# A change to a kernel

A Trainium2 kernel in Tile for eight cores. Each change is traced through the code before it is run; then its result is given, and at the end why.

## The inputs

From the reference program:

~~~python
D_MODEL = 1024
BATCH = 1
SEQ = 512
DEPTH = 1
GRID_W = 64
CTX_LEN = 256
CONV_DIM = D_MODEL
CONV_WIDTH = 31
MLSTM_HEADS = 4
MLSTM_DIM = 2 * D_MODEL
MLSTM_HEAD_DIM = MLSTM_DIM // MLSTM_HEADS
QK_CONV_WIDTH = 5
CHUNK = 128
D_FF = 4 * D_MODEL
N_MOD = 6
EPS = 1e-6
M_INIT = -1e30
IN_SIZES = (CONV_DIM, CONV_DIM, MLSTM_DIM, MLSTM_DIM, MLSTM_DIM, MLSTM_DIM, 4 * MLSTM_HEADS, D_MODEL, D_MODEL)
IN_DIM = sum(IN_SIZES)
IN_SPLITS = tuple(sum(IN_SIZES[:i + 1]) for i in range(len(IN_SIZES) - 1))
kernel_name = 'hybrid_conformer_mlstm_prefix_dit'
_first_inputs = setup_float32
_narrow_inputs = setup_float32
~~~

The reference program's inputs, by name, type and shape, before any split over the cores:

~~~text
x: bfloat16 [1, 512, 1024]
c: bfloat16 [1, 1024]
ctx: bfloat16 [1, 256, 1024]
c_ctx: bfloat16 [1024]
w_mod: bfloat16 [1, 1024, 6144]
b_mod: bfloat16 [1, 6144]
norm1_g: bfloat16 [1, 1024]
w_in: bfloat16 [1, 1024, 12304]
mlstm_gate_b: bfloat16 [1, 16]
qk_conv_w: bfloat16 [1, 5, 4096]
conv_dw_w: bfloat16 [1, 31, 1024]
conv_ln_g: bfloat16 [1, 1024]
conv_ln_b: bfloat16 [1, 1024]
w_conv_out: bfloat16 [1, 1024, 1024]
mlstm_norm_g: bfloat16 [1, 2048]
w_mlstm_out: bfloat16 [1, 2048, 1024]
w_out: bfloat16 [1, 1024, 1024]
norm2_g: bfloat16 [1, 1024]
w_ff1: bfloat16 [1, 1024, 4096]
w_ff2: bfloat16 [1, 4096, 1024]
final_g: bfloat16 [1024]
~~~

## The kernel

This version passes the check below.

~~~python
import concourse.bass as bass
from concourse import mybir
from concourse.libnrt import TRN2_NUM_CORES_PER_NODE as NODE
from concourse.libnrt import PhysicalAddress, get_dma_mask_from_physical, logical_to_physical_core_id
from concourse.replica_groups import get_hbm_peer
BF = mybir.dt.bfloat16
I32 = mybir.dt.int32
POOL = mybir.EngineType.Pool
F32 = mybir.dt.float32
ALU = mybir.AluOpType
ACTF = mybir.ActivationFunctionType
G8 = [list(range(8))]
NEG = -1.0e30
EPS = 1e-6
def input_shard_spec():
    return {
        "w_ff1": (None, None, ("core_a", "core_b", "hbm")),
        "w_ff2": (None, ("core_a", "core_b", "hbm"), None),
    }
def kernel(tc, ins, outs):
    nc = tc.nc
    pid = nc.partition_id()
    hd = pid // 2
    jh = pid % 2
    w_in = ins["w_in"][0, :, :]
    V, S, P = nc.vector, nc.scalar, nc.tensor
    def kview(ap):
        return ap.rearrange("(k p) n -> p k n", p=128)
    sb = tc.tile_pool(name="sb", bufs=1)
    psp = tc.tile_pool(name="ps", bufs=8, space=bass.MemoryType.PSUM)
    with sb as sb, psp as psp, tc.manual_schedule(engines={mybir.EngineType.PE, mybir.EngineType.DVE, mybir.EngineType.Activation, mybir.EngineType.SP, POOL}):
        uid = [0]
        def T(shape, dt=BF, name=None, tag=None):
            uid[0] += 1
            return sb.tile(shape, dt, name=f"{name or 't'}_{uid[0]}", tag=tag or name)
        def PS(shape, dt=F32):
            uid[0] += 1
            return psp.tile(shape, dt, name=f"ps_{uid[0]}", tag="ps")
        dma = nc.sync.dma_start
        def after(ins, on):
            tc.add_manual_dep(ins.ins, on.ins.name, mybir.DependencyInfo(mybir.DependencyClass.Sync, mybir.DependencyReason.DATA), reason="load behind exchange")
        def rsqrt_steps(dst, src, scale, shape, nm):
            v = T(shape, F32, nm + "_v")
            y = T(shape, F32, nm + "_y")
            a = T(shape, F32, nm + "_a")
            V.tensor_scalar(v[:], src, scale, EPS, ALU.mult, ALU.add)
            yield
            vi, yi = v[:].bitcast(I32), y[:].bitcast(I32)
            V.tensor_scalar(yi, vi, -0.5, float(0x5F3759DF), ALU.mult, ALU.add)
            for it in range(2):
                yield
                V.scalar_tensor_tensor(a[:], y[:], -0.5, y[:], ALU.mult, ALU.mult)
                yield
                V.tensor_tensor(a[:], a[:], v[:], ALU.mult)
                yield
                V.scalar_tensor_tensor(dst if it == 1 else y[:], a[:], 1.5, y[:], ALU.add, ALU.mult)
        def rsqrt(dst, src, scale):
            S.activation(dst, src, ACTF.Sqrt, scale=scale, bias=epst[:])
            V.reciprocal(dst, dst)
        def table(func):
            S.activation(warm[:], warm[:], func)
        adma = nc.scalar.dma_start
        rowsA = T([16, 128], BF, "rowsA")
        rowsN = T([16, 128], BF, "rowsN")
        dma(out=rowsA[0:8, :], in_=ins["c"][0, :].rearrange("(k p) -> k p", p=128))
        adma(out=rowsA[8:16, :], in_=ins["c_ctx"][:].rearrange("(k p) -> k p", p=128))
        adma(out=rowsN[0:8, :], in_=ins["norm1_g"][0, :].rearrange("(k p) -> k p", p=128))
        xall = T([128, 6, 1024], BF, "xall")
        xv = ins["x"][0, :, :].rearrange("(i p) n -> p i n", p=128)
        dma(out=xall[:, 2:4, :], in_=xv[:, 0:2, :])
        wm1 = T([128, 8, 256], BF, "wm1")
        dma(out=wm1[:], in_=kview(ins["w_mod"][0, :, bass.ds(pid * 256, 256)]))
        dma(out=rowsN[8:10, :], in_=ins["b_mod"][0, bass.ds(pid * 256, 256)].rearrange("(k p) -> k p", p=128))
        dma(out=xall[:, 4:6, :], in_=xv[:, 2:4, :])
        own = pid * 256
        peer = hd * 512 + (1 - jh) * 256
        wk = T([128, 8, 256], BF, "wk")
        dma(out=wk[:], in_=kview(w_in[:, bass.ds(own + 4096, 256)]))
        wg16 = T([128, 8, 16], BF, "wg16")
        dma(out=wg16[:], in_=kview(w_in[:, 10240:10256]))
        gb16 = T([128, 16], BF, "gb16")
        dma(out=gb16[:], in_=ins["mlstm_gate_b"][0:1, :].to_broadcast([128, 16]))
        rowsQ = T([15, 256], BF, "rowsQ")
        for r0, c0 in ((0, own + 2048), (5, own), (10, peer)):
            dma(out=rowsQ[r0:r0 + 5, :], in_=ins["qk_conv_w"][0, :, bass.ds(c0, 256)])
        ones_bf = T([128, 128], BF, "ones_bf")
        nc.gpsimd.memset(ones_bf[:], 1.0)
        idb = T([128, 128], BF, "idb")
        nc.gpsimd.affine_select(idb[:], ones_bf[:], [[-1, 128]], ALU.is_equal, 0.0, base=0, channel_multiplier=1)
        warm = T([128, 1], F32, "warm")
        V.memset(warm[:], 0.0)
        epst = T([128, 1], F32, "epst")
        V.memset(epst[:], EPS)
        S.activation(warm[:], warm[:], ACTF.Exp)
        rowsB = T([128, 128], BF, "rowsB")
        nc.gpsimd.memset(rowsB[:], 0.0)
        idf = T([128, 128], F32, "idf")
        jf = T([128, 128], F32, "jf")
        onesf = T([128, 128], F32, "onesf")
        triU = T([128, 128], F32, "triU")
        triL = T([128, 128], F32, "triL")
        V.memset(onesf[:], 1.0)
        nc.gpsimd.affine_select(idf[:], onesf[:], [[-1, 128]], ALU.is_equal, 0.0, base=0, channel_multiplier=1)
        LAT = 258
        hT = T([128, 8, 772], BF, "hT")
        V.memset(hT[:, :, 256:258], 0.0)
        V.memset(hT[:, :, 770:772], 0.0)
        kpre = T([128, 2, 774], BF, "kpre")
        V.memset(kpre[:], 0.0)
        zerosf = T([128, 896], BF, "zerosf", tag="D")
        V.memset(zerosf[:], 80.0)
        pwu = PS([128, 512])
        def spin(ps, n):
            for _ in range(n):
                P.matmul(ps, ones_bf[:], kpre[:, 0, 0:512], start=True, stop=True, skip_group_check=True)
        spin(pwu[:], 2)
        pA = PS([128, 16], BF)
        P.transpose(pA[:], rowsA[:], idb[0:16, 0:16])
        spin(pwu[:], 9)
        vc = T([128, 16], F32, "vc")
        V.tensor_copy(vc[:], pA[:])
        ct = T([128, 16], F32, "ct")
        S.activation(ct[:], vc[:], ACTF.Exp, scale=-1.0)
        table(ACTF.Sqrt)
        V.tensor_scalar(ct[:], ct[:], 1.0e30, 1.0, ALU.min, ALU.add)
        V.reciprocal(ct[:], ct[:])
        csil = T([128, 8, 2], BF, "csil")
        V.tensor_tensor(csil[:], ct[:].rearrange("p (v k) -> p k v", v=2), vc[:].rearrange("p (v k) -> p k v", v=2), ALU.mult)
        pA2 = PS([128, 10], BF)
        P.transpose(pA2[:], rowsN[0:10, :], idb[0:10, 0:10])
        pm1 = PS([128, 2, 2])
        for i in range(2):
            for k in range(8):
                P.matmul(pm1[:, i, :], wm1[:, k, i * 128:(i + 1) * 128], csil[:, k, :], start=(k == 0), stop=(k == 7))
        ss = T([128, 6], F32, "ss")
        rr = T([128, 6], F32, "rr")
        dgx = T([128, 6, 128], BF, "dgx")
        def square(i, on_dve):
            junk = T([128, 1024], BF, f"junk{i}", tag=("nM", "mb")[int(on_dve)])
            if on_dve:
                V.scalar_tensor_tensor(junk[:], xall[:, i, :], 1.0, xall[:, i, :], ALU.mult, ALU.mult, accum_out=ss[:, i:i + 1])
            else:
                S.activation(junk[:], xall[:, i, :], ACTF.Square, accum_out=ss[:, i:i + 1])
        def diag(b, n):
            rsqrt(rr[:, b:b + n], ss[:, b:b + n], 1.0 / 1024)
            for i in range(b, b + n):
                V.tensor_scalar(dgx[:, i, :], idb[:], rr[:, i:i + 1], None, ALU.mult)
        square(2, False)
        square(3, True)
        diag(2, 2)
        vA = T([128, 10], F32, "vA")
        V.tensor_copy(vA[:], pA2[:])
        m1s = T([128, 2, 2], F32, "m1s")
        V.tensor_tensor(m1s[:], pm1[:], vA[:, 8:10].unsqueeze(2).to_broadcast([128, 2, 2]), ALU.add)
        m1r = T([128, 8, 4], F32, "m1r")
        with tc.collective(replica_groups=G8, shared_outs=[m1r[:]], sems=1) as cc:
            (rs,) = cc.sems
            cc.remote_dma_broadcast_einops(m1r[:], m1s[:].rearrange("p a b -> p (a b)"), remote_sem=rs, repeat="R p f -> S p R f")
            cc.wait_inc(rs, 16, acquire=[m1r[:]])
        mod1 = cc.last_trigger
        wv = T([128, 8, 256], BF, "wv")
        after(dma(out=wv[:], in_=kview(w_in[:, bass.ds(own + 6144, 256)])), mod1)
        after(dma(out=xall[:, 0:2, :], in_=ins["ctx"][0, :, :].rearrange("(i p) n -> p i n", p=128)), mod1)
        wq = T([128, 8, 512], BF, "wq")
        after(dma(out=wq[:, :, 0:256], in_=kview(w_in[:, bass.ds(own + 2048, 256)])), mod1)
        after(dma(out=wq[:, :, 256:512], in_=kview(w_in[:, bass.ds(peer + 2048, 256)])), mod1)
        wm2 = T([128, 8, 512], BF, "wm2")
        after(dma(out=wm2[:], in_=kview(ins["w_mod"][0, :, bass.ds(2048 + pid * 512, 512)])), mod1)
        dma(out=rowsB[0:31, :], in_=ins["conv_dw_w"][0, :, bass.ds(pid * 128, 128)])
        for r0, nm in ((64, "norm2_g"), (72, "conv_ln_g"), (80, "conv_ln_b")):
            dma(out=rowsB[r0:r0 + 8, :], in_=ins[nm][0, :].rearrange("(k p) -> k p", p=128))
        dma(out=rowsB[88:96, :], in_=ins["final_g"][:].rearrange("(k p) -> k p", p=128))
        dma(out=rowsB[96:98, :], in_=ins["mlstm_norm_g"][0, bass.ds(own, 256)].rearrange("(k p) -> k p", p=128))
        dma(out=rowsB[98:100, :], in_=ins["mlstm_norm_g"][0, bass.ds(peer, 256)].rearrange("(k p) -> k p", p=128))
        dma(out=rowsB[100:104, :], in_=ins["b_mod"][0, bass.ds(2048 + pid * 512, 512)].rearrange("(k p) -> k p", p=128))
        w0 = T([128, 8, 128], BF, "w0")
        w1 = T([128, 8, 128], BF, "w1")
        w7 = T([128, 8, 128], BF, "w7")
        w8 = T([128, 8, 128], BF, "w8")
        wo = T([128, 8, 512], BF, "wo")
        for w_, c0 in ((w1, 1024), (w0, 0)):
            after(dma(out=w_[:], in_=kview(w_in[:, bass.ds(c0 + pid * 128, 128)])), mod1)
        late = []
        late.append(dma(out=wo[:, :, 0:256], in_=kview(w_in[:, bass.ds(own + 8192, 256)])))
        late.append(dma(out=wo[:, :, 256:512], in_=kview(w_in[:, bass.ds(peer + 8192, 256)])))
        for w_, c0 in ((w7, 10256), (w8, 11280)):
            late.append(dma(out=w_[:], in_=kview(w_in[:, bass.ds(c0 + pid * 128, 128)])))
        xo = T([64, 1024], BF, "xo")
        for j in range(2):
            late.append(dma(out=xo[j * 32:(j + 1) * 32, :], in_=ins["x"][0, bass.ds(pid * 32 + j * 256, 32), :]))
        wco = T([128, 8, 1024], BF, "wco")
        late.append(dma(out=wco[:], in_=kview(ins["w_conv_out"][0, :, :])))
        wmo = T([128, 4, 1024], BF, "wmo")
        for i, r0 in enumerate((own, peer)):
            late.append(dma(out=wmo[:, 2 * i:2 * i + 2, :], in_=kview(ins["w_mlstm_out"][0, bass.ds(r0, 256), :])))
        for d_ in late:
            after(d_, mod1)
        nc.gpsimd.affine_select(triU[:], onesf[:], [[1, 128]], ALU.is_ge, 0.0, base=0, channel_multiplier=-1)
        nc.gpsimd.affine_select(triL[:], onesf[:], [[-1, 128]], ALU.is_ge, 0.0, base=0, channel_multiplier=1)
        nc.gpsimd.affine_select(jf[:], onesf[:], [[1, 128]], ALU.is_equal, 0.0, base=-127, channel_multiplier=1)
        mA = m1r[:].rearrange("p r (i v) -> p (r i) v", v=2)
        gsc = T([128, 8, 2], F32, "gsc")
        shf = T([128, 8, 2], F32, "shf")
        def modulate(dst, src, k, v, on_dve):
            if on_dve:
                V.tensor_scalar(dst, src, gsc[:, k, v:v + 1], shf[:, k, v:v + 1], ALU.mult, ALU.add)
            else:
                S.activation(dst, src, ACTF.Identity, bias=shf[:, k, v:v + 1], scale=gsc[:, k, v:v + 1])
        square(4, False)
        square(5, True)
        diag(4, 2)
        V.scalar_tensor_tensor(gsc[:], mA[:, 8:16, :], 1.0, vA[:, 0:8].unsqueeze(2).to_broadcast([128, 8, 2]), ALU.add, ALU.mult)
        V.tensor_copy(shf[:], mA[:, 0:8, :])
        pts = [PS([128, 512]) for _ in range(8)]
        for b in range(2):
            for k in range(8):
                for q in (2 * b, 2 * b + 1):
                    P.matmul(pts[k][:, q * 128:(q + 1) * 128], xall[:, 2 + q, k * 128:(k + 1) * 128], dgx[:, 2 + q, :], start=True, stop=True, skip_group_check=True)
        for k in range(8):
            modulate(hT[:, k, LAT:LAT + 512], pts[k][:], k, 0, k % 2 == 0)
        def ctx_part():
            for kk in range(4):
                pt = PS([128, 2, 256])
                for k in (2 * kk, 2 * kk + 1):
                    for q in range(2):
                        P.matmul(pt[:, k % 2, q * 128:(q + 1) * 128], xall[:, q, k * 128:(k + 1) * 128], dgx[:, q, :], start=True, stop=True, skip_group_check=True)
                for k in (2 * kk, 2 * kk + 1):
                    modulate(hT[:, k, 0:256], pt[:, k % 2, :], k, 1, k % 2 == 1)
        def scol(st):
            return st * 128 if st < 2 else LAT + (st - 2) * 128
        def proj(ps, w, c0, rhs_of):
            for k in range(8):
                P.matmul(ps, w[:, k, c0:c0 + 128], rhs_of(k), start=(k == 0), stop=(k == 7))
        lat = lambda k: hT[:, k, LAT:LAT + 512]
        gt = {}
        def gates():
            gps = PS([128, 6, 16])
            for st in range(6):
                for k in range(8):
                    P.matmul(gps[:, st, :], hT[:, k, scol(st):scol(st) + 128], wg16[:, k, :], start=(k == 0), stop=(k == 7))
            gall = T([128, 6, 16], F32, "gall")
            V.tensor_tensor(gall[:], gps[:], gb16[:].unsqueeze(1).to_broadcast([128, 6, 16]), ALU.add)
            g4 = T([128, 4, 6], F32, "g4")
            V.tensor_copy(g4[:].rearrange("p g s -> p s g").unsqueeze(3), gall[:].rearrange("p s (g h) -> p s g h", h=4)[:, :, :, bass.ds(hd, 1)])
            gi = T([128, 2, 2, 6], F32, "gi")
            V.tensor_copy(gi[:, :, 0, :], g4[:, 0:2, :])
            V.tensor_copy(gi[:, :, 1, 0:2], g4[:, 2:4, 1::-1])
            V.tensor_copy(gi[:, :, 1, 2:6], g4[:, 2:4, 5:1:-1])
            icol, fcol = gi[:, 0, :, :], gi[:, 1, :, :]
            fab = T([128, 2, 6], F32, "fab")
            S.activation(fab[:], fcol, ACTF.Abs)
            S.activation(fab[:], fab[:], ACTF.Exp, scale=-1.0)
            S.activation(fab[:], fab[:], ACTF.Ln, bias=1.0)
            yield
            lf = T([128, 2, 6], F32, "lf")
            V.scalar_tensor_tensor(lf[:], fcol, 0.0, fab[:], ALU.min, ALU.subtract)
            ex = T([128, 2, 6], F32, "ex")
            V.memset(ex[:, :, 0:1], 0.0)
            for d in range(2):
                V.tensor_tensor_scan(ex[:, d, 1:6], onesf[:, 0:5], lf[:, d, 0:5], 0.0, ALU.mult, ALU.add)
            yield
            Fps = PS([128, 2, 6])
            for d in range(2):
                P.matmul(Fps[:, d, :], (triU, triL)[d][:], lf[:, d, :], start=True, stop=False)
                P.matmul(Fps[:, d, :], onesf[:], ex[:, d, :], start=False, stop=True)
            AF = T([128, 2, 2, 12], F32, "AF")
            V.memset(AF[:], 0.0)
            for d in range(2):
                V.tensor_tensor(AF[:, 0, d, 6 * d:6 * d + 6], icol[:, d, :], Fps[:, d, :], ALU.subtract)
                V.tensor_copy(AF[:, 1, d, 6 * d:6 * d + 6], Fps[:, d, :])
            yield
            r12 = T([12, 2, 128], F32, "r12")
            for kd in range(2):
                pr = PS([12, 128])
                P.matmul(pr[:], AF[:, kd, 0, :], idf[:], start=True, stop=False)
                P.matmul(pr[:], AF[:, kd, 1, :], jf[:], start=False, stop=True)
                V.tensor_copy(r12[:, kd, :], pr[:])
            sc12 = T([12, 128], F32, "sc12")
            V.tensor_tensor_scan(sc12[:], r12[:, 0, :], r12[:, 0, :], NEG, ALU.max, ALU.max)
            yield
            ptm = PS([1, 12])
            P.matmul(ptm[:], sc12[:, 127:128], idf[0:12, 0:12], start=True, stop=True)
            crf = T([1, 12], F32, "crf")
            negr = T([1, 5], F32, "negr")
            V.memset(negr[:], NEG)
            V.memset(crf[:], NEG)
            for d in range(2):
                V.tensor_tensor_scan(crf[:, 6 * d + 1:6 * d + 6], ptm[:, 6 * d:6 * d + 5], negr[:], NEG, ALU.max, ALU.max)
            yield
            pcr = PS([12, 1])
            P.matmul(pcr[:], crf[:], onesf[0:1, 0:1], start=True, stop=True)
            crc = T([12, 1], F32, "crc")
            V.tensor_copy(crc[:], pcr[:])
            Mr = T([12, 128], BF, "Mr")
            V.tensor_scalar(Mr[:], sc12[:], crc[:], -1.0, ALU.max, ALU.mult)
            m12 = T([12, 2, 128], F32, "m12")
            V.tensor_tensor(m12[:, 0, :], r12[:, 1, :], Mr[:], ALU.subtract)
            V.tensor_copy(m12[:, 1, :], m12[:, 0, ::-1])
            sel = T([12, 4, 128], BF, "sel")
            selc = T([12, 4], F32, "selc")
            for i in range(2):
                V.tensor_copy(selc[:, i:i + 1], idf[0:12, bass.ds(jh * 2 + (2 + i), 1)])
                V.tensor_copy(selc[:, 2 + i:3 + i], idf[0:12, bass.ds((11 - i) - jh * 2, 1)])
            V.tensor_copy(sel[:], selc[:].unsqueeze(2).to_broadcast([12, 4, 128]))
            yield
            nM = T([128, 2, 256], F32, "nM")
            pb = PS([128, 4, 128])
            for q in range(4):
                P.matmul(pb[:, q, :], sel[:, q, :], Mr[:], start=True, stop=True)
            V.tensor_copy(nM[:, 0, :], pb[:, 0:2, :].rearrange("p a b -> p (a b)"))
            for i in range(2):
                V.tensor_copy(nM[:, 1, i * 128:(i + 1) * 128], pb[:, 2 + i, ::-1])
            pmc = PS([128, 4])
            for d in range(2):
                P.matmul(pmc[:, 2 * d:2 * d + 2], m12[:, d, :], selc[:, 2 * d:2 * d + 2], start=True, stop=True)
            emr = T([128, 4], F32, "emr")
            S.activation(emr[:], pmc[:], ACTF.Exp, scale=-1.0)
            gt["emr"] = emr
            gt["W"] = []
            for d in range(2):
                yield
                D = T([128, 6, 256], F32, f"D{d}", tag=("D", "wm2")[d])
                W = T([128, 6, 256], BF, f"W{d}")
                for st in range(6):
                    pos = st if d == 0 else (1, 0, 5, 4, 3, 2)[st]
                    a_ = AF[:, 0, d, 6 * d + pos:6 * d + pos + 1]
                    if st < 2:
                        V.tensor_scalar(D[:, st, :], nM[:, d, :], a_, None, ALU.add)
                    else:
                        cap = capF if d == 0 else capB
                        V.scalar_tensor_tensor(D[:, st, :], nM[:, d, :], a_,
                                               cap[:, bass.ds(jh * 256 + (384 - 128 * (st - 2)), 256)], ALU.add, ALU.min)
                S.activation(W[:], D[:], ACTF.Exp)
                gt["W"].append(W)
            yield
        gg = gates()
        step = lambda: next(gg, None)
        kTo = T([128, 2, 768], BF, "kTo")
        kTp = T([128, 2, 768], BF, "kTp")
        vto = T([128, 6, 256], BF, "vto")
        vtp = T([128, 6, 256], BF, "vtp")
        def conv_silu(dst, n, wbase, src_of):
            pp = PS([128, 512])
            for m in range(5):
                P.matmul(pp[:, 0:n], dgqk[:, wbase[0], wbase[1] + m, :], src_of(m - 2), start=(m == 0), stop=(m == 4))
            th = T([128, 512], BF, "th", tag=f"th{uid[0] % 3}")
            S.activation(th[:, 0:n], pp[:, 0:n], ACTF.Tanh, scale=0.5)
            return V.scalar_tensor_tensor(dst, th[:, 0:n], 1.0, pp[:, 0:n], ALU.add, ALU.mult)
        def vproj(st):
            pv = PS([128, 256])
            for k in range(8):
                P.matmul(pv[:], hT[:, k, scol(st):scol(st) + 128], wv[:, k, :], start=(k == 0), stop=(k == 7))
            if st % 2:
                V.tensor_copy(vto[:, st, :], pv[:])
            else:
                S.copy(vto[:, st, :], pv[:])
        pls = [PS([128, 512]) for _ in range(2)]
        for k in range(8):
            for c in range(2):
                P.matmul(pls[c][:], wk[:, k, c * 128:(c + 1) * 128], lat(k), start=(k == 0), stop=(k == 7))
        S.copy(kpre[:, 0, 260:772], pls[0][:])
        V.tensor_copy(kpre[:, 1, 260:772], pls[1][:])
        pQ = PS([128, 2, 16], BF)
        for c in range(2):
            P.transpose(pQ[:, c, 0:15], rowsQ[:, c * 128:(c + 1) * 128], idb[0:15, 0:15])
        vQ = T([128, 2, 15], BF, "vQ")
        V.tensor_copy(vQ[:], pQ[:, :, 0:15])
        dgqk = T([128, 2, 16, 128], BF, "dgqk")
        for a, b in ((0, 5), (5, 15)):
            for c in range(2):
                nc.gpsimd.tensor_tensor(dgqk[:, c, a:b, :], idb[:].unsqueeze(1).to_broadcast([128, b - a, 128]),
                                        vQ[:, c, a:b].unsqueeze(2).to_broadcast([128, b - a, 128]), ALU.mult)
        square(0, False)
        square(1, True)
        diag(0, 2)
        for st in (2, 3, 4):
            vproj(st)
        ctx_part()
        vproj(5)
        step()
        hq = T([128, 8, 260], BF, "hq")
        V.tensor_copy(hq[:], hT[:, :, bass.ds(jh * 256 + (LAT - 2), 260)])
        px = PS([128, 2, 256])
        for c in range(2):
            proj(px[:, c, :], wk, c * 128, lambda k: hT[:, k, 0:256])
        V.tensor_copy(kpre[:, :, 2:258], px[:])
        pB = PS([128, 128], BF)
        P.transpose(pB[:], rowsB[:], idb[:])
        vB = T([128, 128], F32, "vB")
        V.tensor_copy(vB[:], pB[:])
        vBb = T([128, 31], BF, "vBb")
        V.tensor_scalar(vBb[:], pB[:, 0:31], 0.5, None, ALU.mult)
        g2c, lng, lnb, fgc = vB[:, 64:72], vB[:, 72:80], vB[:, 80:88], vB[:, 88:96]
        mng = T([128, 4], F32, "mng")
        V.tensor_scalar(mng[:], vB[:, 96:100], 0.5, None, ALU.mult)
        capF = T([128, 896], BF, "capF")
        capB = T([128, 896], BF, "capB")
        nc.gpsimd.affine_select(capF[:], zerosf[:], [[1, 896]], ALU.is_ge, NEG, base=-384, channel_multiplier=-1)
        nc.gpsimd.affine_select(capB[:], zerosf[:], [[-1, 896]], ALU.is_ge, NEG, base=384, channel_multiplier=1)
        step()
        vproj(0)
        step()
        vproj(1)
        pm2 = PS([128, 4])
        for i in range(4):
            for k in range(8):
                P.matmul(pm2[:, i:i + 1], wm2[:, k, i * 128:(i + 1) * 128], csil[:, k, 0:1], start=(k == 0), stop=(k == 7))
        m2s = T([128, 4], F32, "m2s")
        V.tensor_tensor(m2s[:], pm2[:], vB[:, 100:104], ALU.add)
        step()
        for c in range(2):
            conv_silu(kTo[:, c, 256:768], 512, (c, 0), lambda dl: kpre[:, c, 260 + dl:772 + dl])
            conv_silu(kTo[:, c, 0:256], 256, (c, 0), lambda dl: kpre[:, c, 2 + dl:258 + dl])
            step()
        m2r = T([128, 8, 4], F32, "m2r")
        vtf, ktf = vtp[:].rearrange("p a b -> p (a b)"), kTp[:].rearrange("p a b -> p (a b)")
        with tc.collective(replica_groups=G8, shared_outs=[vtf, ktf, m2r[:]], sems=3) as cc:
            cc.remote_dma_broadcast_einops(m2r[:], m2s[:], remote_sem=cc.sems[2], repeat="R p f -> S p R f")
            for i, (d_, s_) in enumerate(((vtf, vto), (ktf, kTo))):
                for arm in tc.SwitchCoreId([POOL], n=NODE):
                    pr_ = get_hbm_peer(arm.pa)
                    cc.remote_dma(d_, s_[:].rearrange("p a b -> p (a b)"), remote_sem=cc.sems[i],
                                  pid=pr_.peer_pid, routing_id=pr_.peer_routing_id, dma_engine_mask=pr_.peer_dma_mask)
            cc.wait_inc(cc.sems[2], 16, acquire=[m2r[:]])
            cc.wait_inc(cc.sems[0], 16, acquire=[vtf])
            cc.wait_inc(cc.sems[1], 16, acquire=[ktf])
        dg31 = T([128, 31, 128], BF, "dg31")
        nc.gpsimd.tensor_tensor(dg31[:], idb[:].unsqueeze(1).to_broadcast([128, 31, 128]),
                                vBb[:, 0:31].unsqueeze(2).to_broadcast([128, 31, 128]), ALU.mult)
        wouts = [T([128, 4, 1024], BF, f"wout{i}", tag=("xall", "wq")[i]) for i in range(2)]
        wf1 = T([128, 8, 512], BF, "wf1", tag="wm2")
        wf2 = T([128, 4, 1024], BF, "wf2", tag="dgqk")
        qpre = T([128, 4, 260], BF, "qpre")
        qT = T([128, 4, 256], BF, "qT")
        for c in range(4):
            pq = PS([128, 260])
            proj(pq[:], wq, c * 128, lambda k: hq[:, k, :])
            S.copy(qpre[:, c, :], pq[:])
            if c == 1:
                step()
            if c == 2:
                step()
        step()
        for c in range(4):
            qi = conv_silu(qT[:, c, :], 256, (c % 2, 5 + 5 * (c // 2)), lambda dl: qpre[:, c, 2 + dl:258 + dl])
        for d_, s_ in ((wouts[0], ins["w_out"][0, 0:512, :]), (wouts[1], ins["w_out"][0, 512:1024, :]),
                       (wf1, ins["w_ff1"][0, :, :]), (wf2, ins["w_ff2"][0, :, :])):
            after(dma(out=d_[:], in_=kview(s_)), qi)
        mB = m2r[:].rearrange("p r f -> p (r f)")
        ga1 = T([128, 8], F32, "ga1")
        V.tensor_scalar(ga1[:], mB[:, 0:8], 0.5, None, ALU.mult)
        sh2 = T([128, 8], BF, "sh2")
        V.tensor_copy(sh2[:], mB[:, 8:16])
        G2 = T([128, 8], F32, "G2")
        V.scalar_tensor_tensor(G2[:], mB[:, 16:24], 1.0, g2c, ALU.add, ALU.mult)
        dg1 = T([128, 8, 128], BF, "row1_dg", tag="kpre")
        for k in range(8):
            nc.gpsimd.tensor_scalar(dg1[:, k, :], idb[:], ga1[:, k:k + 1], None, ALU.mult)
        def bc8(ap):
            return ap.unsqueeze(2).to_broadcast([128, 8, 64])
        def bt(ap):
            return ap.unsqueeze(1).to_broadcast([128, 8, 64])
        def colsum(src):
            ps = PS([128, 64])
            for k in range(8):
                P.matmul(ps[:], ones_bf[:], src(k), start=(k == 0), stop=(k == 7))
            return ps
        Wt, emr = gt["W"], gt["emr"]
        p1 = PS([128, 512])
        proj(p1[:], w1, 0, lat)
        t1 = T([128, 512], BF, "t1")
        S.activation(t1[:], p1[:], ACTF.Tanh, scale=0.5)
        sc = T([128, 6, 256], BF, "sc")
        GW = Wt
        for st in range(6):
            pS = PS([128, 256])
            for c in range(4):
                kk = (kTo if c < 2 else kTp)[:, c % 2, st * 128:(st + 1) * 128]
                P.matmul(pS[:], kk, qT[:, c, :], start=(c == 0), stop=(c == 3))
            S.activation(sc[:, st, :], pS[:], ACTF.Copy, scale=0.25 * 512 ** -0.5)
            if st % 2:
                for d in range(2):
                    V.tensor_tensor(GW[d][:, st - 1:st + 1, :], sc[:, st - 1:st + 1, :], Wt[d][:, st - 1:st + 1, :], ALU.mult)
        p0 = PS([128, 512])
        proj(p0[:], w0, 0, lat)
        u = T([128, 8, 64], BF, "u")
        V.scalar_tensor_tensor(u[:].rearrange("p a b -> p (a b)"), t1[:], 1.0, p0[:], ALU.add, ALU.mult)
        pden = PS([128, 4])
        for j in range(4):
            for st in range(6):
                P.matmul(pden[:, j:j + 1], GW[j // 2][:, st, (j % 2) * 128:(j % 2 + 1) * 128], ones_bf[:, 0:1], start=(st == 0), stop=(st == 5))
        dn = T([128, 4], F32, "dn")
        V.tensor_copy(dn[:], pden[:])
        V.scalar_tensor_tensor(dn[:], dn[:], -1.0, dn[:], ALU.mult, ALU.max)
        V.tensor_tensor(dn[:], dn[:], emr[:], ALU.max)
        V.reciprocal(dn[:], dn[:])
        dgr = T([128, 4, 128], BF, "dgr")
        for j in range(4):
            V.tensor_scalar(dgr[:, j, :], idb[:], dn[:, j:j + 1], None, ALU.mult)
        o1 = T([128, 4, 256], BF, "o1")
        def oproj(c):
            po = PS([128, 256])
            proj(po[:], wo, c * 128, lambda k: hq[:, k, 2:258])
            S.activation(o1[:, c, :], po[:], ACTF.Tanh, scale=0.5)
        def oscale(c):
            V.tensor_scalar(o1[:, c, :], o1[:, c, :], 1.0, mng[:, c:c + 1], ALU.add, ALU.mult)
        oproj(0)
        oproj(1)
        prd = PS([128, 512])
        P.matmul(prd[:], ones_bf[:], dgr[:].rearrange("p a b -> p (a b)"), start=True, stop=True)
        rd = T([128, 2, 256], BF, "rd")
        S.copy(rd[:, 0, :], prd[:, 0:256])
        V.tensor_copy(rd[:, 1, :], prd[:, 256:512])
        Pm = GW[0]
        for g in range(3):
            sl = slice(2 * g, 2 * g + 2)
            for d in range(2):
                V.tensor_tensor(GW[d][:, sl, :], GW[d][:, sl, :], rd[:, d, :].unsqueeze(1).to_broadcast([128, 2, 256]), ALU.mult)
            V.tensor_tensor(Pm[:, sl, :], GW[0][:, sl, :], GW[1][:, sl, :], ALU.add)
        oscale(0)
        oscale(1)
        pc = PS([128, 8, 64])
        taps = [0] + [x for x in range(-15, 16) if x != 0]
        for n, dl in enumerate(taps):
            x0, x1_ = max(0, -dl), 64 - max(0, dl)
            P.matmul(pc[:, :, x0:x1_], dg31[:, dl + 15, :], u[:, :, x0 + dl:x1_ + dl], start=(n == 0), stop=(n == 30), skip_group_check=True)
        ea_s = T([128, 8, 2, 32], BF, "ea_s")
        eb_s = T([128, 8, 2, 2, 32], BF, "eb_s")
        def halves(ps):
            for j in range(2):
                yield j, ps[:, j * 256:(j + 1) * 256].rearrange("p (s t) -> p s t", s=8)
        pxo = PS([128, 8, 64], BF)
        for k in range(8):
            P.transpose(pxo[:, k, :], xo[:, k * 128:(k + 1) * 128], idb[0:64, 0:64])
        row1 = T([128, 1024], BF, "row1", tag="qpre")
        for i in range(2):
            pr = PS([128, 512])
            P.matmul(pr[:], ones_bf[:], dg1[:, 4 * i:4 * i + 4, :].rearrange("p a b -> p (a b)"), start=True, stop=True)
            S.copy(row1[:, i * 512:(i + 1) * 512], pr[:])
        def fold_wout(lo, hi):
            for i in range(lo, hi):
                w_ = wouts[i // 4][:, i % 4, :]
                V.tensor_tensor(w_, w_, row1[:], ALU.mult)
        for j, src in halves(pc[:].rearrange("p a b -> p (a b)")):
            if j:
                V.tensor_copy(ea_s[:, :, j, :], src)
            else:
                S.copy(ea_s[:, :, j, :], src)
        xoT = T([128, 8, 64], F32, "xoT")
        S.copy(xoT[:], pxo[:])
        fold_wout(0, 4)
        ea = T([128, 8, 64], BF, "ea")
        eb = T([128, 8, 2, 64], BF, "eb")
        ebf = eb[:].rearrange("p r c t -> p r (c t)")
        with tc.collective(replica_groups=G8, shared_outs=[ea[:]], sems=1) as cc:
            cc.remote_dma_broadcast_einops(ea[:], ea_s[:].rearrange("p s j t -> p s (j t)"), remote_sem=cc.sems[0], rearrange="R p S f -> S p R f")
            cc.wait_inc(cc.sems[0], 16, acquire=[ea[:]])
        sq = T([128, 4, 256], BF, "sq")
        hm = T([128, 4, 256], BF, "hm")
        phs = [PS([128, 256]) for _ in range(4)]
        for e in range(4):
            vv = vto if e < 2 else vtp
            for st in range(6):
                P.matmul(phs[e][:], vv[:, st, (e % 2) * 128:(e % 2 + 1) * 128], Pm[:, st, :], start=(st == 0), stop=(st == 5))
        for e in range(4):
            S.activation(sq[:, e, :], phs[e][:], ACTF.Square)
        for e in range(2):
            V.tensor_tensor(hm[:, e, :], o1[:, e, :], phs[e][:], ALU.mult)
        oproj(2)
        pmu = colsum(lambda k: ea[:, k, :])
        mu = T([128, 64], F32, "mu")
        V.tensor_scalar(mu[:], pmu[:], 1.0 / 1024, None, ALU.mult)
        xc = T([128, 8, 64], F32, "xc")
        V.tensor_tensor(xc[:], ea[:], bt(mu[:]), ALU.subtract)
        xsq = T([128, 8, 64], BF, "rms_sq")
        S.activation(xsq[:], xc[:], ACTF.Square)
        pss = PS([128, 2])
        for j in range(2):
            for e in range(4):
                P.matmul(pss[:, j:j + 1], sq[:, e, j * 128:(j + 1) * 128], ones_bf[:, 0:1], start=(e == 0), stop=(e == 3))
        oproj(3)
        pvr = colsum(lambda k: xsq[:, k, :])
        oscale(2)
        V.tensor_tensor(hm[:, 2, :], o1[:, 2, :], phs[2][:], ALU.mult)
        rhc = T([128, 2], F32, "rhc")
        rln = T([128, 64], F32, "rln")
        g1 = rsqrt_steps(rhc[:], pss[:], 1.0 / 512, [128, 2], "rhs")
        g2 = rsqrt_steps(rln[:], pvr[:], 1.0 / 1024, [128, 64], "rs")
        next(g1)
        next(g1)
        for _ in range(8):
            next(g2, None)
            next(g1, None)
        zc = T([128, 8, 64], BF, "zc")
        tcv = T([128, 8, 64], BF, "tcv")
        ycin = T([128, 8, 64], BF, "ycin")
        nc.gpsimd.tensor_tensor(xc[:], xc[:], bt(rln[:]), ALU.mult)
        nc.gpsimd.tensor_tensor(xc[:], xc[:], bc8(lng), ALU.mult)
        nc.gpsimd.tensor_tensor(zc[:], xc[:], bc8(lnb), ALU.add)
        oscale(3)
        V.tensor_tensor(hm[:, 3, :], o1[:, 3, :], phs[3][:], ALU.mult)
        dgh = T([128, 2, 128], BF, "dgh")
        for j in range(2):
            V.tensor_scalar(dgh[:, j, :], idb[:], rhc[:, j:j + 1], None, ALU.mult)
        for n, w in ((0, w7), (1, w8)):
            pp = PS([128, 512])
            proj(pp[:], w, 0, lat)
            for j, src in halves(pp[:]):
                S.activation(eb_s[:, :, n, j, :], src, ACTF.Tanh, scale=0.5)
        prh = PS([128, 256])
        P.matmul(prh[:], ones_bf[:], dgh[:].rearrange("p a b -> p (a b)"), start=True, stop=True)
        rh = T([128, 256], BF, "rh")
        S.copy(rh[:], prh[:])
        S.activation(tcv[:], zc[:], ACTF.Tanh, scale=0.5)
        table(ACTF.Sqrt)
        with tc.collective(replica_groups=G8, shared_outs=[ebf], sems=1) as cc:
            cc.remote_dma_broadcast_einops(ebf, eb_s[:].rearrange("p s c j t -> p s (c j t)"), remote_sem=cc.sems[0], rearrange="R p S f -> S p R f")
            cc.wait_inc(cc.sems[0], 16, acquire=[ebf])
        e6r = T([128, 2, 8, 256], BF, "e6r", tag="hT")
        V.scalar_tensor_tensor(ycin[:], tcv[:], 1.0, zc[:], ALU.add, ALU.mult)
        e3s, e3r = [], []
        for g in range(2):
            e3s.append(T([128, 8, 4, 32], BF, f"e3s{g}", tag=("w0", "w1")[g]))
            e3r.append(T([128, 8, 128], BF, f"e3r{g}", tag=("wk", "dg31")[g]))
        for o in range(8):
            pm_ = PS([128, 256])
            for e in range(4):
                P.matmul(pm_[:], wmo[:, e, o * 128:(o + 1) * 128], hm[:, e, :], start=(e == 0), stop=(e == 3))
            V.tensor_tensor(e3s[o // 4][:, :, o % 4, :], pm_[:].rearrange("p (s t) -> p s t", s=8), rh[:].rearrange("p (s t) -> p s t", s=8), ALU.mult)
        with tc.collective(replica_groups=G8, shared_outs=[r[:] for r in e3r], sems=2) as cc:
            for g in range(2):
                cc.remote_dma_broadcast_einops(e3r[g][:], e3s[g][:].rearrange("p s o t -> p s (o t)"), remote_sem=cc.sems[g], rearrange="R p S f -> S p R f")
            for g in range(2):
                cc.wait_inc(cc.sems[g], 16, acquire=[e3r[g][:]])
        fold_wout(4, 8)
        pyc = PS([128, 8, 64])
        for o in range(8):
            for k in range(8):
                P.matmul(pyc[:, o, :], wco[:, k, o * 128:(o + 1) * 128], ycin[:, k, :], start=(k == 0), stop=(k == 7))
        pbi = PS([128, 4])
        fbias = T([128, 4], F32, "fbias")
        for f in range(4):
            for k in range(8):
                P.matmul(pbi[:, f:f + 1], wf1[:, k, f * 128:(f + 1) * 128], sh2[:, k:k + 1], start=(k == 0), stop=(k == 7))
        t7 = T([128, 8, 64], BF, "t7", tag="th2")
        V.tensor_scalar(t7[:], eb[:, :, 0, :], 0.5, 0.5, ALU.mult, ALU.add)
        yA = T([128, 8, 64], BF, "yA", tag="nM")
        V.tensor_tensor(yA[:], t7[:], pyc[:], ALU.mult)
        t8 = T([128, 8, 64], BF, "t8", tag="t1")
        V.tensor_scalar(t8[:], eb[:, :, 1, :], 1.0, None, ALU.add)
        V.tensor_copy(fbias[:], pbi[:])
        pys = [PS([128, 4, 64]) for _ in range(2)]
        for o in range(8):
            for k in range(8):
                P.matmul(pys[o // 4][:, o % 4, :], wouts[k // 4][:, k % 4, o * 128:(o + 1) * 128], yA[:, k, :], start=(o % 4 == 0 and k == 0), stop=False, skip_group_check=True)
        yB = T([128, 8, 64], BF, "yB")
        for g in range(2):
            e3v = e3r[g][:].rearrange("p (h j) f -> p h j f", h=4)
            pym = PS([128, 2, 4, 32])
            for h in range(4):
                P.matmul(pym[:].rearrange("p j o t -> p j (o t)"), idb[:], e3v[:, h, :, :], start=(h == 0), stop=(h == 3))
            V.tensor_tensor(yB[:, 4 * g:4 * g + 4, :].rearrange("p o (j t) -> p j o t", j=2), pym[:],
                            t8[:, 4 * g:4 * g + 4, :].rearrange("p o (j t) -> p j o t", j=2), ALU.mult)
        x1 = T([128, 8, 64], F32, "x1t")
        s2 = T([128, 8, 64], BF, "rms_sq")
        pr2 = PS([128, 64])
        x1g = T([128, 8, 64], F32, "x1g", tag="mb")
        for g in range(2):
            gs = slice(4 * g, 4 * g + 4)
            for o in range(4 * g, 4 * g + 4):
                for k in range(8):
                    P.matmul(pys[g][:, o % 4, :], wouts[k // 4][:, k % 4, o * 128:(o + 1) * 128], yB[:, k, :], start=False, stop=(k == 7), skip_group_check=True)
            V.tensor_tensor(x1[:, gs, :], pys[g][:], xoT[:, gs, :], ALU.add)
            S.activation(s2[:, gs, :], x1[:, gs, :], ACTF.Square)
            V.tensor_tensor(x1g[:, gs, :], x1[:, gs, :], G2[:, gs].unsqueeze(2).to_broadcast([128, 4, 64]), ALU.mult)
        for k in range(8):
            P.matmul(pr2[:], ones_bf[:], s2[:, k, :], start=(k == 0), stop=(k == 7))
        r2 = T([128, 64], F32, "r2")
        rsqrt(r2[:], pr2[:], 1.0 / 1024)
        h2r, h2s = [], []
        for c in range(4):
            h_ = T([128, 2, 64], BF, f"h2s{c}")
            V.tensor_tensor(h_[:], x1g[:, 2 * c:2 * c + 2, :], r2[:].unsqueeze(1).to_broadcast([128, 2, 64]), ALU.mult)
            h2s.append(h_)
            h2r.append(T([128, 8, 128], BF, f"h2r{c}", tag=("kTo", "kTp", "vto", "vtp")[c]))
        with tc.collective(replica_groups=G8, shared_outs=[r[:] for r in h2r], sems=4) as cc:
            for c in range(4):
                cc.remote_dma_broadcast_einops(h2r[c][:], h2s[c][:].rearrange("p k t -> p (k t)"), remote_sem=cc.sems[c], repeat="R p f -> S p R f")
            for c in range(4):
                cc.wait_inc(cc.sems[c], 16, acquire=[h2r[c][:]])
        V.memset(e6r[:], 0.0)
        pw = PS([128, 512])
        for i in range(11):
            P.matmul(pw[:], s2[:, 0:2, :].rearrange("p k t -> p (k t)"), wco[:, i % 8, 0:512], start=True, stop=True)
        fa = T([128, 4, 512], BF, "fa", tag="wv")
        pfs = [PS([128, 512]) for _ in range(4)]
        for k, f in [(k, f) for k in range(5) for f in range(4)] + [(k, f) for f in range(4) for k in range(5, 8)]:
            P.matmul(pfs[f][:], wf1[:, k, f * 128:(f + 1) * 128], h2r[k // 2][:, :, (k % 2) * 64:(k % 2 + 1) * 64], start=(k == 0), stop=(k == 7))
        for f in range(4):
            rl = T([128, 512], BF, f"rl{f}", tag=("t1", "u", "th0", "th1")[f])
            S.activation(rl[:], pfs[f][:], ACTF.Relu, bias=fbias[:, f:f + 1])
            V.tensor_tensor(fa[:, f, :], rl[:], rl[:], ALU.mult)
        fav = fa[:].rearrange("p f (r j t) -> p f j r t", j=2, t=32)
        e5r = [[T([128, 8, 128], BF, f"e5r{j}{g}", tag=("sel", "qT", "wq", "sq")[2 * j + g]) for g in range(2)] for j in range(2)]
        with tc.collective(replica_groups=G8, shared_outs=[r[:] for e in e5r for r in e] + [e6r[:, 0, :, :], e6r[:, 1, :, :]], sems=6) as cc:
            def ff2(j):
                for g in range(2):
                    s_ = T([128, 8, 4, 32], BF, f"e5s{j}{g}", tag=("w0", "w1", "w7", "w8")[2 * j + g])
                    for h in range(2):
                        pz = PS([128, 2, 8, 32])
                        for q in range(2):
                            dt_ = 4 * g + 2 * h + q
                            for f in range(4):
                                P.matmul(pz[:, q, :, :], wf2[:, f, dt_ * 128:(dt_ + 1) * 128], fav[:, f, j, :, :], start=(f == 0), stop=(f == 3))
                        for q in range(2):
                            dt_ = 4 * g + 2 * h + q
                            if q:
                                V.tensor_scalar(s_[:, :, 2 * h + q, :], pz[:, q, :, :], mB[:, 24 + dt_:25 + dt_], None, ALU.mult)
                            else:
                                S.activation(s_[:, :, 2 * h + q, :], pz[:, q, :, :], ACTF.Copy, scale=mB[:, 24 + dt_:25 + dt_])
                    cc.remote_dma_broadcast_einops(e5r[j][g][:], s_[:].rearrange("p s q t -> p s (q t)"), remote_sem=cc.sems[2 * j + g], rearrange="R p S f -> S p R f")
            def final(j):
                pfo = PS([128, 8, 32])
                for g in range(2):
                    for r in range(8):
                        P.matmul(pfo[:, 4 * g:4 * g + 4, :].rearrange("p a b -> p (a b)"), idb[:], e5r[j][g][:, r, :], start=(r == 0), stop=(r == 7))
                x2 = T([128, 8, 32], F32, f"x2t{j}", tag=("xc", "dgr")[j])
                V.tensor_tensor(x2[:], pfo[:], x1[:, :, j * 32:(j + 1) * 32], ALU.add)
                s3 = T([128, 8, 32], BF, f"s3{j}")
                S.activation(s3[:], x2[:], ACTF.Square)
                oT = T([128, 2, 4, 32], BF, f"oT{j}")
                V.tensor_tensor(oT[:].rearrange("p a q t -> p q a t"), x2[:].rearrange("p (q a) t -> p q a t", q=4),
                                fgc.rearrange("p (q a) -> p q a", q=4).unsqueeze(3).to_broadcast([128, 4, 2, 32]), ALU.mult)
                ps3 = PS([128, 1])
                for q in range(4):
                    for k in range(8):
                        P.matmul(ps3[q * 32:q * 32 + 32, :], s3[:, k, :], ones_bf[:, 0:1], start=(k == 0), stop=(k == 7))
                pot = PS([128, 2, 128], BF)
                for a in range(2):
                    P.transpose(pot[:, a, :], oT[:, a, :, :].rearrange("p q t -> p (q t)"), idb[:])
                r3 = T([128, 1], F32, f"r3{j}")
                rsqrt(r3[:], ps3[:], 1.0 / 1024)
                e6s = T([128, 256], BF, f"e6s{j}")
                V.tensor_scalar(e6s[:], pot[:].rearrange("p a d -> p (a d)"), r3[:], None, ALU.mult)
                for arm in tc.SwitchCoreId([POOL], n=2 * NODE):
                    base = arm.logical - arm.logical % 8
                    phys = [logical_to_physical_core_id(base + r, arm.node_id_4) for r in range(8)]
                    mask = [get_dma_mask_from_physical(p_, phys[0]) for p_ in phys]
                    rank = arm.logical % 8
                    pa = PhysicalAddress.from_phys(phys[0])
                    cc.remote_dma(e6r[:, j, rank, :], e6s[:], remote_sem=cc.sems[4 + j], pid=pa.pnc, routing_id=pa.rid, dma_engine_mask=mask[rank])
                    if rank == 0:
                        cc.wait_inc(cc.sems[4 + j], sum(bin(m).count("1") for m in mask), acquire=[e6r[:, j, :, :]])
                for q in range(4):
                    ov = outs[0][0, j * 256:(j + 1) * 256, q * 256:(q + 1) * 256].rearrange("(r t) d -> t r d", t=32)
                    (adma if q % 2 and j else dma)(out=ov, in_=e6r[q * 32:(q + 1) * 32, j, :, :])
            ff2(0)
            ff2(1)
            for j in range(2):
                for g in range(2):
                    cc.wait_inc(cc.sems[2 * j + g], 16, acquire=[e5r[j][g][:]])
            for j in range(2):
                final(j)
~~~

## The check

Each version is built for the chip and then run in the instruction-level simulator with its race detector on. The run must end, and the outputs must be finite and agree with the reference within bounds. A version can fail by a data race, a semaphore race, a deadlock, NaN or inf, wrong values, a read of memory that it has not written, or a refusal by the build. The simulator fills memory that was never written with NaN and refuses most reads of bytes that still belong to an earlier tile. Tile gives a tile its slot at its first write; tiles of one tag take their slots in the order in which the code first writes them, while other ready work may be reordered; a deadlock over slots is found when the kernel is built.

## Change 1, to the kernel above

~~~diff
--- before.py
+++ after.py
@@ -436,10 +436,6 @@
             pq = PS([128, 260])
             proj(pq[:], wq, c * 128, lambda k: hq[:, k, :])
             S.copy(qpre[:, c, :], pq[:])
-            if c == 1:
-                step()
-            if c == 2:
-                step()
         step()
         for c in range(4):
             qi = conv_silu(qT[:, c, :], 256, (c % 2, 5 + 5 * (c // 2)), lambda dl: qpre[:, c, 2 + dl:258 + dl])
@@ -465,26 +461,38 @@
             for k in range(8):
                 P.matmul(ps[:], ones_bf[:], src(k), start=(k == 0), stop=(k == 7))
             return ps
-        Wt, emr = gt["W"], gt["emr"]
         p1 = PS([128, 512])
         proj(p1[:], w1, 0, lat)
         t1 = T([128, 512], BF, "t1")
         S.activation(t1[:], p1[:], ACTF.Tanh, scale=0.5)
         sc = T([128, 6, 256], BF, "sc")
-        GW = Wt
         for st in range(6):
             pS = PS([128, 256])
             for c in range(4):
                 kk = (kTo if c < 2 else kTp)[:, c % 2, st * 128:(st + 1) * 128]
                 P.matmul(pS[:], kk, qT[:, c, :], start=(c == 0), stop=(c == 3))
             S.activation(sc[:, st, :], pS[:], ACTF.Copy, scale=0.25 * 512 ** -0.5)
-            if st % 2:
-                for d in range(2):
-                    V.tensor_tensor(GW[d][:, st - 1:st + 1, :], sc[:, st - 1:st + 1, :], Wt[d][:, st - 1:st + 1, :], ALU.mult)
+            if st == 1:
+                step()
+            if st == 4:
+                step()
+        GW, emr = gt["W"], gt["emr"]
+        for d in range(2):
+            for st in (0, 2, 4):
+                V.tensor_tensor(GW[d][:, st:st + 2, :], sc[:, st:st + 2, :], GW[d][:, st:st + 2, :], ALU.mult)
         p0 = PS([128, 512])
         proj(p0[:], w0, 0, lat)
         u = T([128, 8, 64], BF, "u")
         V.scalar_tensor_tensor(u[:].rearrange("p a b -> p (a b)"), t1[:], 1.0, p0[:], ALU.add, ALU.mult)
+        o1 = T([128, 4, 256], BF, "o1")
+        def oproj(c):
+            po = PS([128, 256])
+            proj(po[:], wo, c * 128, lambda k: hq[:, k, 2:258])
+            S.activation(o1[:, c, :], po[:], ACTF.Tanh, scale=0.5)
+        def oscale(c):
+            V.tensor_scalar(o1[:, c, :], o1[:, c, :], 1.0, mng[:, c:c + 1], ALU.add, ALU.mult)
+        oproj(0)
+        oproj(1)
         pden = PS([128, 4])
         for j in range(4):
             for st in range(6):
@@ -497,38 +505,6 @@
         dgr = T([128, 4, 128], BF, "dgr")
         for j in range(4):
             V.tensor_scalar(dgr[:, j, :], idb[:], dn[:, j:j + 1], None, ALU.mult)
-        o1 = T([128, 4, 256], BF, "o1")
-        def oproj(c):
-            po = PS([128, 256])
-            proj(po[:], wo, c * 128, lambda k: hq[:, k, 2:258])
-            S.activation(o1[:, c, :], po[:], ACTF.Tanh, scale=0.5)
-        def oscale(c):
-            V.tensor_scalar(o1[:, c, :], o1[:, c, :], 1.0, mng[:, c:c + 1], ALU.add, ALU.mult)
-        oproj(0)
-        oproj(1)
-        prd = PS([128, 512])
-        P.matmul(prd[:], ones_bf[:], dgr[:].rearrange("p a b -> p (a b)"), start=True, stop=True)
-        rd = T([128, 2, 256], BF, "rd")
-        S.copy(rd[:, 0, :], prd[:, 0:256])
-        V.tensor_copy(rd[:, 1, :], prd[:, 256:512])
-        Pm = GW[0]
-        for g in range(3):
-            sl = slice(2 * g, 2 * g + 2)
-            for d in range(2):
-                V.tensor_tensor(GW[d][:, sl, :], GW[d][:, sl, :], rd[:, d, :].unsqueeze(1).to_broadcast([128, 2, 256]), ALU.mult)
-            V.tensor_tensor(Pm[:, sl, :], GW[0][:, sl, :], GW[1][:, sl, :], ALU.add)
-        oscale(0)
-        oscale(1)
-        pc = PS([128, 8, 64])
-        taps = [0] + [x for x in range(-15, 16) if x != 0]
-        for n, dl in enumerate(taps):
-            x0, x1_ = max(0, -dl), 64 - max(0, dl)
-            P.matmul(pc[:, :, x0:x1_], dg31[:, dl + 15, :], u[:, :, x0 + dl:x1_ + dl], start=(n == 0), stop=(n == 30), skip_group_check=True)
-        ea_s = T([128, 8, 2, 32], BF, "ea_s")
-        eb_s = T([128, 8, 2, 2, 32], BF, "eb_s")
-        def halves(ps):
-            for j in range(2):
-                yield j, ps[:, j * 256:(j + 1) * 256].rearrange("p (s t) -> p s t", s=8)
         pxo = PS([128, 8, 64], BF)
         for k in range(8):
             P.transpose(pxo[:, k, :], xo[:, k * 128:(k + 1) * 128], idb[0:64, 0:64])
@@ -541,14 +517,39 @@
             for i in range(lo, hi):
                 w_ = wouts[i // 4][:, i % 4, :]
                 V.tensor_tensor(w_, w_, row1[:], ALU.mult)
+        xoT = T([128, 8, 64], F32, "xoT")
+        S.copy(xoT[:], pxo[:])
+        pc = PS([128, 8, 64])
+        taps = [0] + [x for x in range(-15, 16) if x != 0]
+        for n, dl in enumerate(taps):
+            x0, x1_ = max(0, -dl), 64 - max(0, dl)
+            P.matmul(pc[:, :, x0:x1_], dg31[:, dl + 15, :], u[:, :, x0 + dl:x1_ + dl], start=(n == 0), stop=(n == 30), skip_group_check=True)
+            if n == 8:
+                prd = PS([128, 512])
+                P.matmul(prd[:], ones_bf[:], dgr[:].rearrange("p a b -> p (a b)"), start=True, stop=True)
+        rd = T([128, 2, 256], BF, "rd")
+        S.copy(rd[:, 0, :], prd[:, 0:256])
+        V.tensor_copy(rd[:, 1, :], prd[:, 256:512])
+        Pm = GW[0]
+        for g in range(3):
+            sl = slice(2 * g, 2 * g + 2)
+            for d in range(2):
+                V.tensor_tensor(GW[d][:, sl, :], GW[d][:, sl, :], rd[:, d, :].unsqueeze(1).to_broadcast([128, 2, 256]), ALU.mult)
+            V.tensor_tensor(Pm[:, sl, :], GW[0][:, sl, :], GW[1][:, sl, :], ALU.add)
+        oscale(0)
+        oscale(1)
+        fold_wout(0, 3)
+        ea_s = T([128, 8, 2, 32], BF, "ea_s")
+        eb_s = T([128, 8, 2, 2, 32], BF, "eb_s")
+        def halves(ps):
+            for j in range(2):
+                yield j, ps[:, j * 256:(j + 1) * 256].rearrange("p (s t) -> p s t", s=8)
         for j, src in halves(pc[:].rearrange("p a b -> p (a b)")):
             if j:
                 V.tensor_copy(ea_s[:, :, j, :], src)
             else:
                 S.copy(ea_s[:, :, j, :], src)
-        xoT = T([128, 8, 64], F32, "xoT")
-        S.copy(xoT[:], pxo[:])
-        fold_wout(0, 4)
+        fold_wout(3, 8)
         ea = T([128, 8, 64], BF, "ea")
         eb = T([128, 8, 2, 64], BF, "eb")
         ebf = eb[:].rearrange("p r c t -> p r (c t)")
@@ -632,23 +633,16 @@
                 cc.remote_dma_broadcast_einops(e3r[g][:], e3s[g][:].rearrange("p s o t -> p s (o t)"), remote_sem=cc.sems[g], rearrange="R p S f -> S p R f")
             for g in range(2):
                 cc.wait_inc(cc.sems[g], 16, acquire=[e3r[g][:]])
-        fold_wout(4, 8)
         pyc = PS([128, 8, 64])
         for o in range(8):
             for k in range(8):
                 P.matmul(pyc[:, o, :], wco[:, k, o * 128:(o + 1) * 128], ycin[:, k, :], start=(k == 0), stop=(k == 7))
-        pbi = PS([128, 4])
-        fbias = T([128, 4], F32, "fbias")
-        for f in range(4):
-            for k in range(8):
-                P.matmul(pbi[:, f:f + 1], wf1[:, k, f * 128:(f + 1) * 128], sh2[:, k:k + 1], start=(k == 0), stop=(k == 7))
         t7 = T([128, 8, 64], BF, "t7", tag="th2")
         V.tensor_scalar(t7[:], eb[:, :, 0, :], 0.5, 0.5, ALU.mult, ALU.add)
         yA = T([128, 8, 64], BF, "yA", tag="nM")
         V.tensor_tensor(yA[:], t7[:], pyc[:], ALU.mult)
         t8 = T([128, 8, 64], BF, "t8", tag="t1")
         V.tensor_scalar(t8[:], eb[:, :, 1, :], 1.0, None, ALU.add)
-        V.tensor_copy(fbias[:], pbi[:])
         pys = [PS([128, 4, 64]) for _ in range(2)]
         for o in range(8):
             for k in range(8):
@@ -689,8 +683,14 @@
             for c in range(4):
                 cc.wait_inc(cc.sems[c], 16, acquire=[h2r[c][:]])
         V.memset(e6r[:], 0.0)
+        pbi = PS([128, 4])
+        fbias = T([128, 4], F32, "fbias")
+        for f in range(4):
+            for k in range(8):
+                P.matmul(pbi[:, f:f + 1], wf1[:, k, f * 128:(f + 1) * 128], sh2[:, k:k + 1], start=(k == 0), stop=(k == 7))
+        V.tensor_copy(fbias[:], pbi[:])
         pw = PS([128, 512])
-        for i in range(11):
+        for i in range(8):
             P.matmul(pw[:], s2[:, 0:2, :].rearrange("p k t -> p (k t)"), wco[:, i % 8, 0:512], start=True, stop=True)
         fa = T([128, 4, 512], BF, "fa", tag="wv")
         pfs = [PS([128, 512]) for _ in range(4)]
~~~

### Trace

1. Hunks in diff order.
 - Hunk a: the `step()` calls at `c == 1` and `c == 2` in the q projection loop go. One `step()` after the loop stays.
 - Hunk b: the read of `gt["W"]` and `gt["emr"]` moves below the score loop, which gains `step()` at `st == 1` and `st == 4`. The GW products become one loop after it. This touches `gates()` tiles `D0` and `D1`, with tags `D` and `wm2`, and `W0` and `W1`.
 - Hunk c: `o1`, `oproj`, `oscale`, `oproj(0)` and `oproj(1)` move above `pden`.
 - Hunk d: `prd`, `rd`, `Pm`, `pc`, `ea_s`, `eb_s` and `halves` leave their old place and return below `row1`. `prd` is now written inside the `pc` tap loop at `n == 8`.
 - Hunk e: `xoT` moves up; `fold_wout` is split (0,3) and (3,8).
 - Hunk f: `fold_wout(4, 8)` and `pbi`/`fbias` leave the e3 part.
 - Hunk g: `pbi`/`fbias` return after `V.memset(e6r[:], 0.0)`, and the `pw` loop drops from 11 to 8.

2. Which segment does each `step()` run? The yields of `gates()` are: 1 after `fab`; 2 after the `ex` scan; 3 after `AF`; 4 after `sc12`; 5 after `crf`; 6 after `sel`; 7 at the head of `for d` with d=0, so segment 7 builds `nM` and `emr`; 8 at the head with d=1, so segment 8 builds `D0` and `W0`; 9 after the loop, so segment 9 builds `D1` and `W1`. Calls before the q loop: after `vproj(5)` (1), after `capB` (2), after `vproj(0)` (3), after `m2s` (4), and two in the k conv loop (5, 6). Formerly `c == 1`, `c == 2` and the call after the loop ran 7, 8 and 9. Now the call after the loop runs 7, `st == 1` runs 8 and `st == 4` runs 9. The total is still nine.

3. Is `gt["W"]` complete when `GW, emr = gt["W"], gt["emr"]` is reached? Segment 8 appends `W0` and segment 9 appends `W1`, both while st runs 0 to 5. The list has two entries and `emr` was set in segment 7, so the Python names resolve. Each product reads `sc[:, st:st+2]` for st = 0, 2, 4, all six columns written by the score loop.

4. Does moving segments 8 and 9 alter the order within a tag? Segment 8 first writes `D0`, tag `D`. The other tile there is `zerosf`, read only by the two `affine_select` calls for `capF` and `capB`, which come earlier and depend on nothing later. That tag is sound.

5. Segment 9 first writes `D1`, whose tag is `("D", "wm2")[d]`, so `wm2`. The pool is `bufs=1`, so the tag has one slot. Its tiles are `wm2` (8·512·2 = 8192 B a partition), `D1` (6·256·4 = 6144 B) and `wf1 = T([128, 8, 512], BF, "wf1", tag="wm2")`. In the passing code the first writes came in the order `wm2` (DMA after `mod1`), `D1` (segment 9, right after the q loop), then `wf1` (DMA after the qT conv loop). The call `wf1 = T(...)` stands before the q loop in both versions, but the slot goes by first write, so the old order was sound.

6. In the new code the line `(wf1, ins["w_ff1"][0, :, :])` in the DMA list still stands right after the qT conv loop, and `after(..., qi)` ties it only to the last conv. Segment 9 now runs at `st == 4` of the score loop, well below that. The order on tag `wm2` becomes `wm2`, `wf1`, `D1`.

7. When may `D1` take the slot from `wf1`? Only after all accessors of `wf1` finish. They are the `pbi` matmuls (hunk g) and `P.matmul(pfs[f][:], wf1[:, k, ...], h2r[k // 2]...)`, both after the h2 exchange. The `pfs` products need `h2r`, which comes from `x1g`, from `yB`, from `e3r`, from `hm`, from `phs`, from `Pm = GW[0]`, and `Pm` adds `GW[1]`, which is `W1`. `W1` comes from `S.activation(W[:], D[:], ACTF.Exp)` on `D1`. So `D1` waits for `wf1` to be released, and its last reader waits for data derived from `D1`.

8. Could the scheduler escape? `tc.manual_schedule` lists PE, DVE, Activation, SP and Pool, and first writes of one tag follow the code's order anyway. Even if other work were shuffled, the data chain from `D1` to the `wf1` readers remains. There is also an engine cycle: DVE stops at the first `D[:, st, :]` write of d=1, and every later DVE instruction, `hm` and `x1` included, sits behind it. The Trainium skill's page on PSUM states that the VectorE queue is strict FIFO. The cycle does not depend on timing.

9. Could `D1` get other space? `T` passes `tag=tag or name`, here `wm2`, and `bufs=1` gives no second slot. The cycle stands.

10. Tags shared by the other moved tiles: `row1` takes `qpre`, whose readers are the q convs above it. `yA` takes `nM` after the `junk` tile and `nM` itself; `nM`'s last reads are in segment 9, above `yA`. `t8` takes `t1` after `u` has read it. `wout1` takes `wq` after the q projection. None of these inverts.

11. `prd` inside the `pc` loop: each is its own PSUM tile, and two live tiles do not share a bank, so the `start=True` of `prd` clears bits only in its own bank. `dgr` is written before it. At `n == 8` PE waits for DVE's reciprocal chain, which does not need `pc`. That place closes.

12. `fbias` in hunk g is written from `pbi` before the Relu activations read it as `bias`. `sh2` is made far earlier. `fold_wout(3, 8)` completes all eight folds, index 3 in `wouts[0]` and 4 to 7 in `wouts[1]`, before `pys` reads them. The `pw` loop of 8 writes a tile that nobody reads.

13. `oproj(0)` and `oproj(1)` move above `pden`; they read `wo` and `hq`, both ready, and write `o1` before `oscale` uses it. Nothing is lost there.

14. Weighing: the only fault is the inverted order on tag `wm2`, where `D1` must wait for `wf1` while the readers of `wf1` need `D1`'s result. It holds on every schedule, and such a slot deadlock is found at build, before any value is produced. The forecast is a deadlock.

Verdict before the run: it deadlocks (chance of passing: 3 in 100).

### Result

The version deadlocked.

~~~text
concourse.bass_interp.DeadlockException: Deadlock detected!
Tile D1_159_1099 (needed by I-1101, InstTensorScalarPtr from kernel.py::328) is waiting for a slot of tag 'wm2' of pool 'sb' (bufs=1); all of that tag's slots are held by wf1_125_935.
If the tiles on a line above must be live at the same time, raise bufs= for their tag or give some of them another tag.
Core 0, ins I-1102, InstTensorScalarPtr from kernel.py::328 deadlocked waiting for instruction I-1101, InstTensorScalarPtr from kernel.py::328 to start in instruction I-1102
Core 0, ins I-1103, InstTensorScalarPtr from kernel.py::331 deadlocked waiting for instruction I-1102, InstTensorScalarPtr from kernel.py::328 to start in instruction I-1103
Core 0, ins I-1104, InstTensorScalarPtr from kernel.py::331 deadlocked waiting for instruction I-1103, InstTensorScalarPtr from kernel.py::331 to start in instruction I-1104
Core 0, ins I-1105, InstTensorScalarPtr from kernel.py::331 deadlocked waiting for instruction I-1104, InstTensorScalarPtr from kernel.py::331 to start in instruction I-1105
Core 0, ins I-1107, InstActivation from kernel.py::333 deadlocked waiting for instruction I-1105, InstTensorScalarPtr from kernel.py::331 to complete in instruction I-1107
Core 0, ins I-1107, InstActivation from kernel.py::333 deadlocked waiting for instruction I-1102, InstTensorScalarPtr from kernel.py::328 to complete in instruction I-1107
Core 0, ins I-1107, InstActivation from kernel.py::333 deadlocked waiting for instruction I-1104, InstTensorScalarPtr from kernel.py::331 to complete in instruction I-1107
Core 0, ins I-1107, InstActivation from /o
~~~

## Trying a fix

Steps 6 to 9 found this: `D1_159_1099`, needed by I-1101, waits for the one slot of tag `wm2`, held by `wf1_125_935`. The repair must put the first write of `wf1` behind segment 9, keeping the new `step()` places and the single slot.

~~~diff
--- before.py
+++ after.py
@@ -441,5 +441,5 @@
             qi = conv_silu(qT[:, c, :], 256, (c % 2, 5 + 5 * (c // 2)), lambda dl: qpre[:, c, 2 + dl:258 + dl])
         for d_, s_ in ((wouts[0], ins["w_out"][0, 0:512, :]), (wouts[1], ins["w_out"][0, 512:1024, :]),
-                       (wf1, ins["w_ff1"][0, :, :]), (wf2, ins["w_ff2"][0, :, :])):
+                       (wf2, ins["w_ff2"][0, :, :])):
             after(dma(out=d_[:], in_=kview(s_)), qi)
         mB = m2r[:].rearrange("p r f -> p (r f)")
@@ -477,4 +477,5 @@
             if st == 4:
                 step()
+        after(dma(out=wf1[:], in_=kview(ins["w_ff1"][0, :, :])), qi)
         GW, emr = gt["W"], gt["emr"]
         for d in range(2):
~~~

The order on `wm2` becomes `wm2`, `D1`, `wf1`. The load waits for the `Exp` that reads `D1`, and its own readers `pbi` and `pfs` stand far below. On SP only the output stores follow it, and `wf2` uses tag `dgqk`. No tag, size or slot count changes. What remains is a fault hidden by the deadlock, in the moved `prd`, folds or PSUM order; counting those finds none. Chance of passing: 92 in 100.

The patched version passed the check.

The run confirms that loading `wf1` behind segment 9 clears the slot deadlock, and no second fault showed; the patched version was not run on a chip. The patch cures the fault with no order beyond what the single slot needs. It gives up the overlap of the `wf1` load with the first five turns of the score loop. Another place to mend is the tag of `D1`, given one whose next tile is first written later; no run tried that.

## Why change 1 failed

Tiles of one tag take its slot in the order in which the code first writes them, and with `bufs=1` the later one waits until every access to the earlier one is done. The check states the order of first writes.

Before the change, all nine `step()` calls stood above the DMA list, so `D1` was written and read before the load of `wf1` could claim the slot.

On a chip. The build stops while the instructions are being ordered, so no program exists and nothing reaches a chip.

The trace in hindsight. The forecast was right. Step 6 decided it, by ordering `wf1` before `D1`; step 7 closed the cycle through `W1`, and step 2's count of nine calls holds on recount.

Step 7 is false in "They are the `pbi` matmuls": the DMA that writes `wf1` is an accessor too. Step 10 is false in "the `junk` tile": three tiles, from `square(2, False)`, `square(4, False)` and `square(0, False)`, carry tag `nM`. Neither slip touches the finding.

The patched version keeps the other moved pieces and passes, so the conclusions of steps 11 to 13 hold for the simulator as well.

To carry over. When a change moves the first write of a tile that shares a tag, list the tag's first writes in code order again, and check that no tile whose slot a later one must take is freed only by work that needs the later tile's data or stands behind its first write in an engine's order.
